# A change to a kernel

A Trainium2 kernel in Tile. Each change is traced through the code before it is run; then its result is given, and at the end why.

## The inputs

From the reference program:

~~~python
D_MODEL = 1024
BATCH = 1
SEQ = 512
DEPTH = 2
N_A = DEPTH // 2
N_B = DEPTH - N_A
GLA_HEADS = 4
GLA_QK = D_MODEL // 2
GLA_V = D_MODEL
GLA_HEAD_K = GLA_QK // GLA_HEADS
GLA_HEAD_V = GLA_V // GLA_HEADS
GATE_RANK = 16
GATE_TAU = 16.0
GLA_CHUNK = 64
GLA_IN = 2 * GLA_QK + 2 * GLA_V + GATE_RANK
SB_HEADS = 16
SB_HEAD_DIM = D_MODEL // SB_HEADS
BLOCK_Q = 128
D_FF = 4 * D_MODEL
DEEPNORM_ALPHA = (2.0 * DEPTH) ** 0.25
DEEPNORM_BETA = (8.0 * DEPTH) ** -0.25
LN_EPS = 1e-5
RMS_EPS = 1e-6
kernel_name = "yoco_gla_stickbreaking_deepnorm"
_drawn_inputs = setup_inputs
def setup_inputs(seed: int = 0) -> dict:
    key = jax.random.key(seed)
    ks = jax.random.split(key, 16)
    nrm = lambda k, shape, s: jax.random.normal(k, shape, jnp.float32) * s
    return {
        "x": nrm(ks[0], (BATCH, SEQ, D_MODEL), 1.0),
        "gla_w_in": nrm(ks[1], (N_A, D_MODEL, GLA_IN), D_MODEL ** -0.5),
        "gla_w_a2": nrm(ks[2], (N_A, GATE_RANK, GLA_QK), GATE_RANK ** -0.5),
        "gla_b_a": nrm(ks[3], (N_A, GLA_QK), 0.1),
        "gla_norm_g": 1.0 + nrm(ks[4], (N_A, GLA_HEAD_V), 0.02),
        "gla_w_o": nrm(ks[5], (N_A, GLA_V, D_MODEL), GLA_V ** -0.5 * DEEPNORM_BETA),
        "kv_w": nrm(ks[6], (D_MODEL, 2 * D_MODEL), D_MODEL ** -0.5),
        "sb_w_q": nrm(ks[7], (N_B, D_MODEL, D_MODEL), D_MODEL ** -0.5),
        "sb_w_o": nrm(ks[8], (N_B, D_MODEL, D_MODEL), D_MODEL ** -0.5 * DEEPNORM_BETA),
        "mlp_w_up": nrm(ks[9], (DEPTH, D_MODEL, D_FF), D_MODEL ** -0.5),
        "mlp_w_down": nrm(ks[10], (DEPTH, D_FF, D_MODEL), D_FF ** -0.5 * DEEPNORM_BETA),
        "ln_g": 1.0 + nrm(ks[11], (DEPTH, 2, D_MODEL), 0.02),
        "ln_b": nrm(ks[12], (DEPTH, 2, D_MODEL), 0.02),
    }
def setup_inputs(seed=0):
    import zlib
    import numpy as np
    out = dict(_drawn_inputs(seed))
    spreads = {}
    factors = {'gla_b_a': 6.289, 'gla_norm_g': 8.0}
    for name, (base, spread) in spreads.items():
        noise = np.random.default_rng([zlib.crc32(name.encode()), seed]).standard_normal(out[name].shape)
        drawn = base * np.exp(spread * noise) if base else spread * noise
        out[name] = __import__('jax').numpy.asarray(drawn.astype(out[name].dtype))
    for name, factor in factors.items():
        out[name] = (out[name] * factor).astype(out[name].dtype)
    return out
~~~

## The kernel

This version passes the check below.

~~~python
import math
from contextlib import ExitStack
import concourse.bass as bass
import concourse.tile as tile
from concourse import mybir
from concourse._compat import with_exitstack
F32 = mybir.dt.float32
F32R = mybir.dt.float32r
I32 = mybir.dt.int32
AF = mybir.ActivationFunctionType
ALU = mybir.AluOpType
P = 128
S = 512
D = 1024
NT = S // P
NK = D // P
DFF = 4096
QK = 512
HV = 256
GH = 4
RANK = 16
CH = 64
SBH = 16
DH = 64
ALPHA = 4.0 ** 0.25
LN_EPS = 1e-5
RMS_EPS = 1e-6
ZCAP = 40.0
@with_exitstack
def yoco_kernel(ctx: ExitStack, tc: tile.TileContext, x, gla_w_in, gla_w_a2, gla_b_a, gla_norm_g,
                gla_w_o, kv_w, sb_w_q, sb_w_o, mlp_w_up, mlp_w_down, ln_g, ln_b, out):
    nc = tc.nc
    x2 = x[0]
    out2 = out[0]
    w_in = gla_w_in[0]
    const = ctx.enter_context(tc.tile_pool(name="const", bufs=1))
    big = ctx.enter_context(tc.tile_pool(name="big", bufs=1))
    wts = ctx.enter_context(tc.tile_pool(name="wts", bufs=1))
    psp = ctx.enter_context(tc.tile_pool(name="psp", bufs=8, space=bass.MemoryType.PSUM))
    uid = [0]
    def nm(s):
        uid[0] += 1
        return f"{s}{uid[0]}"
    def bank():
        return psp.tile([P, 512], F32, tag="b", name=nm("ps"))
    def row_tile():
        return big.tile([P, D], F32, tag="h", bufs=4, name=nm("h"))
    def unit(dtype):
        return big.tile([P, 4, 512], dtype, tag="T", bufs=8, name=nm("T"))
    def split_piece(src, a):
        raw = wts.tile([P, 1024], F32, tag="raw", bufs=3, name=nm("raw"))
        nc.sync.dma_start(out=raw.rearrange("p (a b) -> p a b", a=a), in_=src)
        return split_tile(raw, a)
    def split_tile(raw, a):
        v = lambda w: w.rearrange("p (a b) -> p a b", a=a)
        hi = wts.tile([P, 1024], F32R, tag="hi", bufs=6, name=nm("hi"))
        nc.scalar.activation(hi, raw, AF.Copy)
        lo = wts.tile([P, 1024], F32R, tag="lo", bufs=6, name=nm("lo"))
        nc.vector.tensor_tensor(lo, raw, hi.bitcast(F32), op=ALU.subtract)
        return v(hi), v(lo)
    def block(w, r0, c0):
        return w[r0:r0 + 256, c0:c0 + 512].rearrange("(a p) c -> p a c", p=P)
    def pieces_512(w, r0, nkt, c0):
        got = []
        for kp in range(nkt // 2):
            hi, lo = split_piece(block(w, r0 + 256 * kp, c0), 2)
            got += [(hi[:, 0, :], lo[:, 0, :]), (hi[:, 1, :], lo[:, 1, :])]
        return got
    def piece_128(w, c0):
        hi, lo = split_piece(w[:, c0:c0 + 128].rearrange("(a p) c -> p a c", p=P), 8)
        return [(hi[:, k, :], lo[:, k, :]) for k in range(8)]
    def mm3(ps, a, b, first, last):
        nc.tensor.matmul(ps, lhsT=a[0], rhs=b[0], start=first, stop=False)
        nc.tensor.matmul(ps, lhsT=a[0], rhs=b[1], start=False, stop=False)
        nc.tensor.matmul(ps, lhsT=a[1], rhs=b[0], start=False, stop=last)
    def put(hi, lo, ps, keep=lambda ins: ins):
        keep(nc.scalar.activation(hi, ps, AF.Copy))
        keep(nc.vector.tensor_tensor(lo, ps, hi.bitcast(F32), op=ALU.subtract))
    class Split:
        def __init__(self, n=2):
            self.hi, self.lo = [], []
            for _ in range(n):
                self.grow()
        def grow(self):
            self.hi.append(unit(F32R))
            self.lo.append(unit(F32R))
        def k(self, kt, c0=0, cn=512):
            u, i = divmod(kt, 4)
            return self.hi[u][:, i, c0:c0 + cn], self.lo[u][:, i, c0:c0 + cn]
    def transpose_into(sp, u, t, src, **how):
        ps = bank()
        for i in range(4):
            nc.tensor.transpose(out=ps[:, 128 * i:128 * i + 128], in_=src[:, 128 * i:128 * i + 128], identity=ident)
        c = slice(128 * t, 128 * t + 128)
        put(sp.hi[u][:, :, c], sp.lo[u][:, :, c], ps.rearrange("p (a b) -> p a b", a=4), **how)
    nc.scalar.preload_act_table_set("natural_log_exp_and_others")
    def tri(pool, name, dtype, val, fill, pattern, op, mult, base=0):
        t = pool.tile([P, P], dtype, name=name)
        nc.gpsimd.memset(t, val)
        nc.gpsimd.affine_select(out=t, in_=t, pattern=pattern, compare_op=op, fill=fill, base=base,
                                channel_multiplier=mult)
        return t
    ident = tri(const, "ident", F32, 0.0, 1.0, [[-1, P]], ALU.not_equal, 1)
    mhalf = const.tile([P, GH * NT], F32, name="mhalf")
    nc.gpsimd.memset(mhalf, -0.5)
    def lnvec(l, i):
        g = const.tile([P, D], F32, tag="lng", name=nm("lng"))
        b = const.tile([P, D], F32, tag="lnb", name=nm("lnb"))
        nc.sync.dma_start(out=g, in_=ln_g[l, i].partition_broadcast(P))
        nc.sync.dma_start(out=b, in_=ln_b[l, i].partition_broadcast(P))
        return g, b
    def lncols(l, i):
        g = const.tile([P, NK], F32, tag="gcol", name=nm("gcol"))
        b = const.tile([P, NK], F32, tag="bcol", name=nm("bcol"))
        nc.sync.dma_start(out=g, in_=ln_g[l, i].rearrange("(k p) -> p k", p=P))
        nc.sync.dma_start(out=b, in_=ln_b[l, i].rearrange("(k p) -> p k", p=P))
        return g, b
    def small(n, tag):
        return const.tile([P, n], F32, tag=tag, bufs=2, name=nm(tag))
    class Rows:
        def __init__(self):
            self.h = row_tile()
            self.st = self.less = None
        def add(self, n, ps, first, last=False, op=ALU.add):
            h = self.h[:, 512 * n:512 * n + 512]
            if first:
                nc.vector.scalar_tensor_tensor(h, h, ALPHA, ps, op0=ALU.mult, op1=op)
            else:
                nc.vector.tensor_tensor(h, h, ps, op=op)
            if last:
                self.stat(n, h)
        def stat(self, n, h):
            if self.st is None:
                self.st = const.tile([P, 2, 6], F32, tag="bst", bufs=5, name=nm("bst"))
            nc.vector.bn_stats(out=self.st[:, n, :], in_=h)
        def stats(self):
            mv = small(2, "mv")
            nc.vector.bn_aggr(out=mv, in_=self.st)
            self.st = None
            ve = small(1, "ve")
            nc.vector.tensor_scalar(ve, mv[:, 1:2], LN_EPS, None, op0=ALU.add)
            rs = small(1, "rs")
            nc.gpsimd.tensor_tensor(rs, ve, mhalf[:, 0:1], op=ALU.pow)
            self.mean, self.rs = mv[:, 0:1], rs
        def centre(self):
            nc.vector.tensor_scalar(self.h, self.h, self.mean, self.rs, op0=ALU.subtract, op1=ALU.mult)
        def affine(self, vec):
            for v, op in zip(vec, (ALU.mult, ALU.add)):
                for n in range(2):
                    c = slice(512 * n, 512 * n + 512)
                    nc.vector.tensor_tensor(self.h[:, c], self.h[:, c], v[:, c], op=op)
        def stats_apart(self, work):
            room = work()
            junk = room[:, 0:D]
            total, less, squares, ve, rs = (room[:, D + 8 * i:D + 8 * i + 1] for i in range(5))
            nc.scalar.activation(junk, self.h, AF.Copy, accum_out=total)
            nc.vector.tensor_scalar(less, total, -1.0 / D, None, op0=ALU.mult)
            nc.scalar.activation(junk, self.h, AF.Square, bias=less, accum_out=squares)
            nc.vector.tensor_scalar(ve, squares, 1.0 / D, LN_EPS, op0=ALU.mult, op1=ALU.add)
            nc.gpsimd.tensor_tensor(rs, ve, mhalf[:, 0:1], op=ALU.pow)
            self.less, self.rs = less, rs
        def norm(self, vec, done, pieces):
            g, b = vec
            h = self.h
            if self.less is not None:
                first = nc.vector.scalar_tensor_tensor(h, h, self.less, g, op0=ALU.add, op1=ALU.mult)
            else:
                first = nc.vector.scalar_tensor_tensor(h, h, self.mean, g, op0=ALU.subtract, op1=ALU.mult)
            tc.keep_in_program_order(first)
            for c in pieces:
                nc.vector.scalar_tensor_tensor(h[:, c], h[:, c], self.rs, b[:, c], op0=ALU.mult, op1=ALU.add)
                done(c)
    def turn_affine(sp, u, t, src, cols, y):
        g, b = cols
        ps = bank()
        for i in range(4):
            nc.tensor.transpose(out=ps[:, 128 * i:128 * i + 128], in_=src[:, 128 * i:128 * i + 128], identity=ident)
        for i in range(4):
            k, c = 4 * u + i, slice(128 * i, 128 * i + 128)
            nc.scalar.activation(y[:, c], ps[:, c], AF.Identity, bias=b[:, k:k + 1], scale=g[:, k:k + 1])
        c = slice(128 * t, 128 * t + 128)
        put(sp.hi[u][:, :, c], sp.lo[u][:, :, c], y.rearrange("p (a b) -> p a b", a=4))
    def by_tiles(mm):
        for t in range(NT):
            mm(t)
            yield t
            if t > 0:
                yield ~(t - 1)
    def finish(steps, cols, hs, sp, work):
        def turn(t, work):
            for u in range(2):
                turn_affine(sp, u, t, hs[t].h[:, 512 * u:512 * u + 512], cols, work())
        rest = list(range(NT))
        for t in steps:
            if t < 0:
                turn(~t, work)
                rest.remove(~t)
            else:
                hs[t].stats()
                hs[t].centre()
        return [lambda work, t=t: turn(t, work) for t in rest]
    def rows(sp, t, pcs, ks):
        ps = bank()
        for i, k in enumerate(ks):
            mm3(ps, sp.k(k, 128 * t, 128), pcs[i], i == 0, i == len(ks) - 1)
        return ps
    def cols(sp, pcs, mid=None):
        ps = bank()
        for k in range(8):
            if mid:
                mid(k)
            mm3(ps, pcs[k], sp.k(k), k == 0, k == 7)
        return ps
    K8 = range(8)
    A0, A1 = slice(0, 64), slice(64, P)
    def seven(a1, a2, weights, pool, hs, fresh, norms=(), mid=None, ends=False):
        tt = nc.vector.tensor_tensor
        lo_t, hi_t = slice(0, 256), slice(256, 512)
        a11, a21, a12, a22 = a1[:, :, lo_t], a1[:, :, hi_t], a2[:, :, lo_t], a2[:, :, hi_t]
        bs = []
        def more(b, h, k, j):
            nc.gpsimd.dma_start(out=b.rearrange("p (a b) -> p a b", a=2), in_=weights(k, h, j), accum_op=ALU.add)
        for h in range(2):
            four_b = []
            for k, j, other in ((1, 1, (0, 1)), (0, 1, (0, 0)), (0, 0, None), (1, 0, None)):
                b = pool.tile([P, 1024], F32, tag="B", bufs=8, name=nm("B"))
                nc.sync.dma_start(out=b.rearrange("p (a b) -> p a b", a=2), in_=weights(k, h, j))
                if other:
                    more(b, h, *other)
                four_b.append(b)
            bs.append(four_b)
        def split_a(a):
            u = unit(F32R)
            put(u[:, :, lo_t], u[:, :, hi_t], a)
            return lambda k, s: (u[:, k, 128 * s:128 * s + 128], u[:, k, 256 + 128 * s:384 + 128 * s])
        def split_b(i):
            got = []
            for h in range(2):
                hi, lo = split_tile(bs[h][i], 2)
                got += [(hi[:, 0, :], lo[:, 0, :]), (hi[:, 1, :], lo[:, 1, :])]
            return got
        def plain_b(k, j):
            got = []
            for h in range(2):
                hi, lo = split_piece(weights(k, h, j), 2)
                got += [(hi[:, 0, :], lo[:, 0, :]), (hi[:, 1, :], lo[:, 1, :])]
            return got
        seen = set()
        ys, xs, zs = ([None, None] for _ in range(3))
        def add(s, banks, i, j, last=False):
            hs[2 * i + s].add(j, banks[s], fresh and (i, j, s) not in seen, last and 2 * i + s in norms,
                              ALU.subtract if j else ALU.add)
            seen.add((i, j, s))
        def part(s, a, b, banks, opens, closes):
            if opens:
                banks[s] = bank()
            for k in range(4):
                for x, y in ((0, 0), (0, 1), (1, 0)):
                    nc.tensor.matmul(banks[s], lhsT=a(k, s)[x], rhs=b[k][y],
                                     start=opens and (k, x, y) == (0, 0, 0),
                                     stop=closes and (k, x, y) == (3, 1, 0), skip_group_check=True)
        def product(a, b, banks, opens, closes, i, j, last=False):
            for s in range(2):
                part(s, a, b, banks, opens, closes)
                add(s, banks, i, j, last)
        s1, s2 = (lambda u: (u[:, :, lo_t], u[:, :, hi_t]))(unit(F32))
        product(split_a(a11), split_b(2), ys, True, False, 0, 0)
        second = split_a(a12), split_b(3)
        if mid:
            mid()
        minus = lambda out, a, b: nc.vector.scalar_tensor_tensor(out, a, -1.0, b, op0=ALU.mult, op1=ALU.subtract)
        tt(s2, a11, a21, op=ALU.subtract)
        seventh = split_a(s2)
        tt(s1, a22, a21, op=ALU.subtract)
        third = split_a(s1), split_b(1)
        minus(s2, s1, a11)
        for h, (b22, b12, b11, b21) in enumerate(bs):
            if ends:
                more(b11, h, 0, 1)
                more(b11, h, 1, 1)
            else:
                tt(b11, b22, b11, op=ALU.add)
        product(*second, xs, True, True, 0, 0, last=True)
        fourth = split_a(s2), split_b(2)
        product(*third, zs, True, False, 1, 1)
        minus(a12, a12, s2)
        for h, (b22, b12, b11, b21) in enumerate(bs):
            if ends:
                for k, j in ((0, 0), (0, 1), (1, 1)):
                    more(b21, h, k, j)
            else:
                tt(b21, b21, b11, op=ALU.add)
        product(*fourth, ys, False, False, 0, 1)
        p3, p7 = (split_a(a12), plain_b(1, 1)), (seventh, split_b(0))
        p4 = split_a(a22), split_b(3)
        for s in range(2):
            part(s, *p3, zs, False, True)
            add(s, zs, 0, 1, last=True)
            yield s
        for s in range(2):
            part(s, *p7, ys, False, False)
            add(s, ys, 1, 1, last=True)
            yield ~s
        for s in range(2):
            part(s, *p4, ys, False, True)
            add(s, ys, 1, 0, last=True)
            yield 2 + s
    gl = tc.tile_pool(name="gla", bufs=1, reuse_waits="tile")
    glp = gl.__enter__()
    gp = tc.tile_pool(name="gate", bufs=1, reuse_waits="tile")
    amask = tri(glp, "amask", I32, 1, 0.0, [[1, P]], ALU.is_ge, -1)
    normg = glp.tile([P, HV], F32, name="normg")
    cs = glp.tile([P, GH, S], F32, name="cs")
    ss = glp.tile([P, GH, NT], F32, name="ss")
    rstd = glp.tile([P, GH, NT], F32, name="rstd")
    gtp = gp.__enter__()
    onerow = gtp.tile([CH, 1], F32, name="onerow")
    nc.gpsimd.memset(onerow, 0.0)
    nc.gpsimd.affine_select(out=onerow, in_=onerow, pattern=[[0, 1]], compare_op=ALU.not_equal, fill=1.0,
                            base=-RANK, channel_multiplier=1)
    def gate_weights():
        wa_raw = gtp.tile([P, 8, RANK], F32, name="wa_raw")
        nc.sync.dma_start(out=wa_raw, in_=w_in[:, 2 * QK + 2 * D:].rearrange("(a p) c -> p a c", p=P))
        wa = gtp.tile([P, 8, P], F32R, name="wa")
        nc.gpsimd.memset(wa.bitcast(F32), 0.0)
        nc.scalar.activation(wa[:, :, 0:RANK], wa_raw, AF.Copy)
        nc.vector.tensor_tensor(wa[:, :, 32:32 + RANK], wa_raw, wa[:, :, 0:RANK].bitcast(F32), op=ALU.subtract)
        a2 = gtp.tile([P, QK], F32, name="a2")
        nc.gpsimd.memset(a2, 0.0)
        for o in (0, CH):
            nc.sync.dma_start(out=a2[o:o + RANK, :], in_=gla_w_a2[0])
            nc.sync.dma_start(out=a2[o + RANK:o + RANK + 1, :], in_=gla_b_a[0:1, :])
            nc.sync.dma_start(out=a2[o + 32:o + 32 + RANK, :], in_=gla_w_a2[0])
        a2_hi = gtp.tile([P, QK], F32R, name="a2_hi")
        a2_lo = gtp.tile([P, QK], F32R, name="a2_lo")
        put(a2_hi, a2_lo, a2)
        nc.sync.dma_start(out=normg, in_=gla_norm_g[0].partition_broadcast(P))
        return wa, a2_hi, a2_lo
    xs, pss = [row_tile() for _ in range(NT)], [bank() for _ in range(NT)]
    pcs = []
    xT = Split()
    vT = [(unit(F32R), unit(F32R)) for _ in range(2)]
    warm = bank()
    for i in range(9):
        nc.tensor.transpose(out=warm[:, :P], in_=ident, identity=ident)
    todo = []
    for u in range(2):
        for t in range(NT):
            nc.sync.dma_start(out=xs[t][:, 512 * u:512 * u + 512],
                              in_=x2[128 * t:128 * t + 128, 512 * u:512 * u + 512])
            if t % 2 == 0:
                trio = [wts.tile([P, 1024], dt, tag=tag, bufs=n, name=nm(tag))
                        for tag, dt, n in (("raw", F32, 3), ("hi", F32R, 6), ("lo", F32R, 6))]
            raw, hi, lo = (w[:, 512 * (t % 2):512 * (t % 2) + 512] for w in trio)
            k = 4 * u + t
            nc.sync.dma_start(out=raw, in_=w_in[128 * k:128 * k + 128, 2 * QK:2 * QK + 512])
            transpose_into(xT, u, t, xs[t][:, 512 * u:512 * u + 512], keep=tc.keep_in_program_order)
            put(hi, lo, raw, keep=tc.keep_in_program_order)
            pcs.append((hi, lo))
            if k == 5:
                wa, a2_hi, a2_lo = gate_weights()
            todo.append([(t, q) for q in range(4 * u, k)] + [(j, k) for j in range(t + 1)])
            for i in range((10, 4)[k] if k < 2 else 0):
                nc.tensor.transpose(out=warm[:, :P], in_=ident, identity=ident)
            for j, kk in todo.pop(0) if len(todo) > 1 else ():
                mm3(pss[j], xT.k(kk, 128 * j, 128), pcs[kk], kk == 0, kk == 7)
    for j, kk in todo.pop():
        mm3(pss[j], xT.k(kk, 128 * j, 128), pcs[kk], kk == 0, kk == 7)
    for t in range(NT):
        put(vT[0][0][:, t, :], vT[0][1][:, t, :], pss[t])
    gmask = gtp.tile([P, S], F32, name="gmask")
    nc.gpsimd.memset(gmask, 1.0)
    nc.gpsimd.memset(gmask.rearrange("p (c i) -> p c i", i=CH)[:, :, 0:1], 0.0)
    ps = bank()
    for k in range(8):
        xh, xl = xT.k(k)
        nc.tensor.matmul(ps, lhsT=wa[:, k, :], rhs=xh, start=(k == 0), stop=False)
        nc.tensor.matmul(ps, lhsT=wa[:, k, :], rhs=xl, start=False, stop=(k == 7))
    a1 = gtp.tile([P, S], F32R, name="a1")
    nc.scalar.activation(a1[:CH, :], ps[:CH, :], AF.Identity, bias=onerow)
    nc.vector.scalar_tensor_tensor(a1[CH:, :], ps[:CH, :], onerow, a1[:CH, :].bitcast(F32), op0=ALU.add,
                                   op1=ALU.subtract)
    pcs = pieces_512(w_in, 0, 8, 2 * QK + 512)
    for h in range(GH):
        ps = rows(xT, h, pcs, K8)
        put(vT[1][0][:, h, :], vT[1][1][:, h, :], ps)
        ps = bank()
        c = slice(128 * h, 128 * h + 128)
        nc.tensor.matmul(ps, lhsT=a2_hi[:, c], rhs=a1, start=True, stop=False)
        nc.tensor.matmul(ps, lhsT=a2_lo[:, c], rhs=a1, start=False, stop=True)
        e = gtp.tile([P, S], F32, tag="e", bufs=3, name=nm("e"))
        nc.vector.tensor_scalar(e, ps, -1.0, ZCAP, op0=ALU.mult, op1=ALU.min)
        nc.scalar.activation(e, e, AF.Exp)
        nc.scalar.activation(e, e, AF.Ln, bias=1.0)
        nc.vector.scalar_tensor_tensor(e, ps, -1.0, e, op0=ALU.mult, op1=ALU.max)
        nc.vector.tensor_tensor_scan(cs[:, h, :], gmask, e, 0.0, op0=ALU.mult, op1=ALU.add)
    os_ = [row_tile() for _ in range(NT)]
    gp.__exit__(None, None, None)
    hp = tc.tile_pool(name="heads", bufs=1, reuse_waits="tile")
    hdp = hp.__enter__()
    def g2(dtype=F32):
        return hdp.tile([P, 512], dtype, tag="g2", bufs=16, name=nm("g"))
    def halves(src, n=512):
        hi, lo = g2(F32R), g2(F32R)
        put(hi[:, :n], lo[:, :n], src[:, :n])
        return hi, lo
    c4 = lambda a: a.rearrange("p (t c i) -> p t c i", c=2, i=CH)
    class Head:
        def __init__(self, h):
            self.h = h
        def decays(self):
            h = self.h
            b = cs[:, h, :]
            b3 = b.rearrange("p (c i) -> p c i", i=CH)
            last = b3[:, :, CH - 1:CH]
            self.e1, self.e2, self.e3 = g2(), g2(), g2()
            nc.vector.tensor_tensor(self.e3.rearrange("p (c i) -> p c i", i=CH), b3,
                                    last.broadcast_to([P, 8, CH]), op=ALU.subtract)
            nc.scalar.activation(self.e2, b, AF.Exp, scale=1.0 / 16.0)
            nc.scalar.activation(self.e3, self.e3, AF.Exp, scale=1.0 / 16.0)
            nc.scalar.activation(self.e1, b, AF.Exp, scale=-1.0 / 16.0)
            dec = hdp.tile([P, NT, 2], F32, tag="dec", bufs=2, name=nm("dec"))
            nc.scalar.activation(dec.rearrange("p a (b o) -> p (a b) o", o=1), last, AF.Exp, scale=-1.0 / 16.0)
            self.dec2 = hdp.tile([P, NT, 1], F32, tag="dec2", bufs=2, name=nm("dec2"))
            nc.vector.tensor_tensor(self.dec2, dec[:, :, 0:1], dec[:, :, 1:2], op=ALU.mult)
            self.fq = hdp.tile([P, NT, 2, 1], F32, tag="fq", bufs=2, name=nm("fq"))
            self.fk = hdp.tile([P, NT, 2, 1], F32, tag="fk", bufs=2, name=nm("fk"))
            nc.gpsimd.memset(self.fq, 1.0)
            nc.gpsimd.memset(self.fk, 1.0)
            nc.gpsimd.tensor_copy(out=self.fq[:, :, 1, :], in_=dec[:, :, 0:1])
            nc.gpsimd.tensor_copy(out=self.fk[:, :, 0, :], in_=dec[:, :, 1:2])
        def keys(self):
            ps = cols(xT, piece_128(w_in, QK + 128 * self.h))
            self.kd, self.ke, self.k2 = self.e2, self.e3, g2()
            nc.vector.tensor_tensor(self.ke, ps, self.e3, op=ALU.mult)
            nc.vector.tensor_tensor(self.kd, ps, self.e2, op=ALU.mult)
            nc.vector.tensor_tensor(c4(self.k2), c4(self.ke), self.fk.broadcast_to([P, NT, 2, CH]), op=ALU.mult)
        def queries(self):
            ps = cols(xT, piece_128(w_in, 128 * self.h))
            self.qd, self.q2 = self.e1, g2()
            nc.vector.scalar_tensor_tensor(self.qd, ps, 128.0 ** -0.5, self.e1, op0=ALU.mult, op1=ALU.mult)
            nc.vector.tensor_tensor(c4(self.q2), c4(self.qd), self.fq.broadcast_to([P, NT, 2, CH]), op=ALU.mult)
            self.q2 = halves(self.q2)
        def scores(self):
            kd, qd, ke = self.kd, self.qd, self.ke
            kps = bank()
            for t in range(NT - 1):
                c = slice(128 * t, 128 * t + 128)
                nc.tensor.transpose(out=kps[:, c], in_=self.k2[:, c], identity=ident)
            self.kr = halves(kps, 384)
            aps = bank()
            for t in range(NT):
                c = slice(128 * t, 128 * t + 128)
                early, later = slice(128 * t, 128 * t + CH), slice(128 * t + CH, 128 * t + 128)
                for rows_, w, a, b in ((A0, kd, early, early), (A1, kd, later, later), (A0, ke, early, later)):
                    nc.tensor.matmul(aps[rows_, b], lhsT=w[:, a], rhs=qd[:, b], start=True, stop=True)
            att = g2()
            nc.gpsimd.memset(att, 0.0)
            for rows_, b in ((A0, slice(0, P)), (A1, slice(CH, P))):
                v = lambda w: w[rows_, :].rearrange("p (t c) -> p t c", t=NT)[:, :, b]
                nc.vector.copy_predicated(v(att), amask[rows_, b].unsqueeze(1).broadcast_to([64, NT, b.stop - b.start]),
                                          v(aps))
            self.att = halves(att)
        def outputs(self):
            h = self.h
            vc = 256 * (h % 2)
            v = lambda t: tuple(w[:, t, vc:vc + HV] for w in vT[h // 2])
            part = lambda w, t: tuple(a[:, 128 * t:128 * t + 128] for a in w)
            sts, splits = [None], [None]
            for t in range(NT - 1):
                ups = bank()[:, :HV]
                mm3(ups, part(self.kr, t), v(t), True, True)
                st = hdp.tile([P, HV], F32, tag="state", bufs=4, name=nm("state"))
                if t == 0:
                    nc.vector.tensor_copy(out=st, in_=ups)
                else:
                    nc.vector.scalar_tensor_tensor(st, sts[t], self.dec2[:, t, :], ups, op0=ALU.mult, op1=ALU.add)
                sts.append(st)
                splits.append([hdp.tile([P, HV], F32R, tag="split", bufs=6, name=nm("split")) for _ in range(2)])
                put(*splits[-1], st)
            for t in range(NT):
                ops = bank()[:, :HV]
                mm3(ops, part(self.att, t), v(t), True, t == 0)
                if t > 0:
                    mm3(ops, part(self.q2, t), splits[t], False, True)
                junk = hdp.tile([P, HV], F32, tag="junk", bufs=2, name=nm("junk"))
                nc.scalar.activation(junk, ops, AF.Square, accum_out=ss[:, h, t:t + 1])
                nc.vector.tensor_tensor(os_[t][:, HV * h:HV * h + HV], ops, normg, op=ALU.mult)
            nc.vector.tensor_scalar(ss[:, h, :], ss[:, h, :], 1.0 / HV, RMS_EPS, op0=ALU.mult, op1=ALU.add)
            nc.gpsimd.tensor_tensor(rstd[:, h, :], ss[:, h, :], mhalf[:, :NT], op=ALU.pow)
    heads = [Head(h) for h in range(GH)]
    heads[0].decays()
    heads[0].keys()
    heads[0].queries()
    for h in range(1, GH):
        heads[h].decays()
        heads[h].keys()
        heads[h - 1].scores()
        heads[h].queries()
        heads[h - 1].outputs()
    onT = []
    def gate(t, n, pcs):
        ps = rows(xT, t, pcs, K8)
        sg = sgs()
        nc.scalar.activation(sg, ps, AF.Silu)
        for j in range(2):
            h = 2 * n + j
            c = slice(HV * h, HV * h + HV)
            nc.vector.scalar_tensor_tensor(os_[t][:, c], os_[t][:, c], rstd[:, h, t:t + 1],
                                           sg[:, HV * j:HV * j + HV], op0=ALU.mult, op1=ALU.mult)
    def turn_gated(t, n):
        ps = bank()
        for i in range(4):
            c = slice(128 * i, 128 * i + 128)
            nc.tensor.transpose(out=ps[:, c], in_=os_[t][:, 512 * n + 128 * i:512 * n + 128 * i + 128], identity=ident)
        nc.scalar.activation(onT[n][:, :, 128 * t:128 * t + 128], ps.rearrange("p (a b) -> p a b", a=4), AF.Copy)
    pcs = pieces_512(w_in, 0, 8, 2 * QK + D)
    heads[3].scores()
    sgs = g2
    gate(0, 0, pcs)
    heads[3].outputs()
    hp.__exit__(None, None, None)
    op = tc.tile_pool(name="gated", bufs=1, reuse_waits="tile")
    opp = op.__enter__()
    def sgs():
        return opp.tile([P, 512], F32, tag="sg", bufs=4, name=nm("sg"))
    onT.append(unit(F32))
    for t in (1, 2, 3):
        gate(t, 0, pcs)
        turn_gated(t - 1, 0)
    pcs = pieces_512(w_in, 0, 8, 2 * QK + D + 512)
    onT.append(unit(F32))
    gate(0, 1, pcs)
    turn_gated(3, 0)
    for t in (1, 2, 3):
        gate(t, 1, pcs)
        turn_gated(t - 1, 1)
    tc.keep_in_program_order(nc.scalar.preload_act_table_set("sigmoid_and_others"))
    hs = [Rows() for _ in range(NT)]
    for t in range(NT):
        nc.sync.dma_start(out=hs[t].h, in_=x2[128 * t:128 * t + 128, :])
    vec, vcols = lnvec(0, 0), lncols(0, 0)
    steps = seven(*onT, lambda k, h, j: block(gla_w_o[0], 512 * k + 256 * h, 512 * j), opp, hs, True, norms=range(NT),
                  mid=lambda: turn_gated(3, 1), ends=True)
    hT = Split()
    late = finish(steps, vcols, hs, hT, sgs)
    op.__exit__(None, None, None)
    gl.__exit__(None, None, None)
    NG = DFF // 512
    def mlp(l, hT, late, vec, done):
        ml = tc.tile_pool(name=nm("mlp"), bufs=1, reuse_waits="tile")
        mlp_ = ml.__enter__()
        def four():
            return mlp_.tile([P, 4, 512], F32, tag="s2", bufs=3, name=nm("s2"))
        def work(n=1):
            return four()[:, 0:n, :].rearrange("p a b -> p (a b)")
        def up(g):
            pcs = pieces_512(mlp_w_up[l], 0, 8, 512 * g)
            pss = [bank() for _ in range(4)]
            for c0, cn in ((0, 256), (256, 256)) if g == 0 else ((0, 512),):
                steps = [(k, f) for k in range(6) for f in range(4)] + [(k, f) for f in range(4) for k in (6, 7)]
                for k, f in steps:
                    if g == 0 and c0 == f == 0 and (k == 5 or k == 4 and len(late) > 1):
                        late.pop(0)(work)
                    mm3(pss[f][:, c0:c0 + cn], tuple(w[:, 128 * f:128 * f + 128] for w in pcs[k]),
                        hT.k(k, c0, cn), k == 0, k == 7)
            s2 = four()
            for f in range(4):
                nc.scalar.activation(s2[:, f, :], pss[f], AF.Relu)
                if g < NG - 2 or f % 2:
                    nc.vector.tensor_tensor(s2[:, f, :], pss[f], s2[:, f, :], op=ALU.mult)
                else:
                    nc.scalar.activation(s2[:, f, :], s2[:, f, :], AF.Square)
            return s2
        def down(g, **how):
            return seven(*sq[g:g + 2], lambda k, h, j: block(mlp_w_down[l], 512 * (g + k) + 256 * h, 512 * j), mlp_,
                         hs, g == 0, **how)
        sq = [up(0), up(1)]
        for h in hs:
            h.affine(vec)
        for g in range(0, NG - 2, 2):
            sq.append(up(g + 2))
            for _ in down(g):
                pass
            sq.append(up(g + 3))
        steps = down(NG - 2, norms=range(NT) if l == 0 else (2, 3), ends=True)
        got = done(steps, work)
        ml.__exit__(None, None, None)
        return got
    h2T = Split(0)
    def done0(steps, work):
        h2T.grow()
        h2T.grow()
        return finish(steps, lncols(0, 1), hs, h2T, work)
    late = mlp(0, hT, late, vec, done0)
    sbx = tc.tile_pool(name="sb", bufs=1, reuse_waits="tile")
    sbp = sbx.__enter__()
    low = tri(sbp, "low", F32, 0.0, -1.0e30, [[-1, P]], ALU.is_gt, 1)
    begin = sbp.tile([P, 6 * P], F32, name="begin")
    nc.gpsimd.memset(begin, 0.0)
    nc.gpsimd.memset(begin[:, 511:512], 1.0)
    begins = (begin[:, 0:512], begin[:, 128:640], begin[:, 256:768])
    kls = [sbp.tile([P, 2, S], F32R, name=f"kl{i}") for i in range(2)]
    for kl in kls:
        nc.gpsimd.memset(kl[DH:P, 0, :].bitcast(F32), 0.0)
        nc.gpsimd.memset(kl[0:DH, 1, :].bitcast(F32), 0.0)
    def chain():
        return sbp.tile([P, S], F32, tag="w", bufs=6, name=nm("w"))
    vs = [unit(F32), unit(F32)]
    for n in range(2):
        pcs = pieces_512(kv_w, 0, 8, D + 512 * n)
        for t in range(NT):
            nc.scalar.activation(vs[n][:, t, :], rows(h2T, t, pcs, K8), AF.Copy)
            if late:
                late.pop(0)(chain)
    HALVES = ((A0, A1), (A1, A0))
    class Pair:
        def __init__(self, p):
            self.p = p
        def keys(self):
            ps = cols(h2T, piece_128(kv_w, P * self.p))
            self.kh = sbp.tile([P, 2, S], F32R, tag="kh", bufs=2, name=nm("kh"))
            self.kl = kls[self.p % 2]
            for a, (own, other) in enumerate(HALVES):
                nc.scalar.activation(self.kh[own, a, :], ps[own, :], AF.Copy)
                nc.vector.tensor_tensor(self.kl[own, a, :], ps[own, :], self.kh[own, a, :].bitcast(F32),
                                        op=ALU.subtract)
                nc.gpsimd.tensor_copy(out=self.kh[other, a, :], in_=self.kh[own, a, :])
        def queries(self, mid=None):
            ps = cols(h2T, piece_128(sb_w_q[0], P * self.p), mid)
            self.qs = sbp.tile([P, 2, S], F32R, tag="qs", bufs=2, name=nm("qs"))
            for a, (own, other) in enumerate(HALVES):
                nc.scalar.activation(self.qs[own, a, :], ps[own, :], AF.Copy, scale=DH ** -0.5)
                nc.vector.scalar_tensor_tensor(self.qs[other, a, :], ps[own, :], DH ** -0.5,
                                               self.qs[own, a, :].bitcast(F32), op0=ALU.mult, op1=ALU.subtract)
        def weights(self):
            self.ws = []
            for kind, segs in ((0, ((0, 3, 0),)), (1, ((0, 2, 0), (0, 0, 384))), (0, ((1, 3, 0),)),
                               (1, ((1, 2, 0), (1, 0, 384))), (2, ((0, 1, 0), (1, 1, 256)))):
                z = bank()
                for a, i, f in segs:
                    q = self.qs[:, a, P * i:P * i + P]
                    n = P * (i + 1)
                    for k, end in ((self.kh, False), (self.kl, True)):
                        nc.tensor.matmul(z[:, f:f + n], lhsT=q, rhs=k[:, a, 0:n], start=not end, stop=end)
                z4 = z.rearrange("p (b c) -> p b c", c=P)
                last = (z4[:, 3:4, :], z4[:, 2:4, :], z4[:, 1::2, :])[kind]
                nc.vector.tensor_tensor(last, last, low.unsqueeze(1).broadcast_to([P, last.shape[1], P]), op=ALU.add)
                r = sbp.tile([P, S + 1], F32, tag="r", bufs=3, name=nm("r"))
                w = chain()
                nc.gpsimd.memset(r[:, S:S + 1], 1.0)
                rb = r[:, 0:S]
                nc.scalar.activation(rb, z, AF.Sigmoid, scale=-1.0)
                nc.scalar.activation(w, z, AF.Sigmoid)
                down = rb[:, ::-1]
                nc.vector.tensor_tensor_scan(down, down, begins[kind][:, ::-1], 1.0, op0=ALU.mult, op1=ALU.max)
                (nc.vector if kind == 2 else nc.gpsimd).tensor_tensor(w, w, r[:, 1:S + 1], op=ALU.mult)
                self.ws.append((segs, w))
        def turn(self):
            self.wt = [sbp.tile([P, 13 * P], F32, tag="wt", bufs=2, name=nm("wt")) for _ in range(2)]
            for segs, w in self.ws:
                ps = bank()
                for b in range(4):
                    nc.tensor.transpose(out=ps[:, P * b:P * b + P], in_=w[:, P * b:P * b + P], identity=ident)
                for a, i, f in segs:
                    wt = self.wt[a]
                    base = wt[:, P * i:P * i + P]
                    to = bass.AP(base.tensor, base.offset, [list(base.ap[0]), [3 * P, i + 1], [1, P]])
                    nc.scalar.activation(to, ps[:, f:f + P * (i + 1)].rearrange("p (a b) -> p a b", b=P), AF.Copy)
                yield
        def outputs(self, hi, lo):
            ops = bank()
            for j in range(NT):
                n = P * (NT - j)
                for a in range(2):
                    hd = 2 * self.p + a
                    nc.tensor.matmul(ops[HALVES[a][0], P * j:512],
                                     lhsT=vs[hd // 8][:, j, DH * (hd % 8):DH * (hd % 8) + DH],
                                     rhs=self.wt[a][:, 512 * j:512 * j + n], start=(j == 0), stop=(j == NT - 1),
                                     skip_group_check=True)
            put(hi, lo, ops)
    NP = SBH // 2
    TAKE = {4: 1, 5: 1, 6: 1, 7: 1}
    pairs = [Pair(p) for p in range(NP)]
    oA = Split(1)
    parts = [(oA.hi[0][:, i, :], oA.lo[0][:, i, :]) for i in range(4)]
    vec, vcols = lnvec(0, 1), lncols(1, 0)
    pairs[0].keys()
    pairs[0].queries()
    pairs[1].keys()
    pairs[0].weights()
    pairs[1].queries()
    for p in range(NP):
        if p + 2 < NP:
            pairs[p + 2].keys()
            made = pairs[p].turn()
            pairs[p + 2].queries(lambda k: [next(made, None) for _ in range(TAKE.get(k, 0))])
            for _ in made:
                pass
        else:
            n = p - (NP - 2)
            pcs = pieces_512(sb_w_o[0], 0, 4, 512 * n)
            made = pairs[p].turn()
            for t in range(NT):
                hs[t].add(n, rows(oA, t, pcs, range(4)), True)
                for _ in range((0, 1, 2, 2)[t]):
                    next(made, None)
        if p + 1 < NP:
            pairs[p + 1].weights()
        if 1 <= p <= NT:
            hs[p - 1].affine(vec)
        if p in (4, 6):
            u = unit(F32R)
            parts += [(u[:, i, :], u[:, 2 + i, :]) for i in range(2)]
        pairs[p].outputs(*parts[p])
    pcs = [pieces_512(sb_w_o[0], 512, 4, 512 * n) for n in range(2)]
    h3T = Split()
    vec = lnvec(1, 0)
    def part2(t):
        c = slice(P * t, P * t + P)
        pss = [bank(), bank()]
        for n, k in ((0, 0), (0, 1), (0, 2), (1, 0), (0, 3), (1, 1), (1, 2), (1, 3)):
            mm3(pss[n], tuple(o[:, c] for o in parts[4 + k]), pcs[n][k], k == 0, k == 3)
        for n in range(2):
            hs[t].add(n, pss[n], False, True)
    late = finish(by_tiles(part2), vcols, hs, h3T, chain)
    sbx.__exit__(None, None, None)
    def done1(steps, work):
        vec = lnvec(1, 1)
        def store(t, c):
            nc.sync.dma_start(out=out2[128 * t:128 * t + 128, c], in_=hs[t].h[:, c])
        def norm(t):
            cuts = (0, 1024) if t < NT - 1 else (0, 512, 768, 1024)
            hs[t].norm(vec, lambda c: store(t, c), [slice(*c) for c in zip(cuts, cuts[1:])])
        for t in steps:
            if t < 0:
                norm(~t)
            elif t < 2:
                hs[t].stats_apart(lambda: work(4))
            else:
                hs[t].stats()
        norm(2)
        norm(3)
    mlp(1, h3T, late, vec, done1)
_INS = ['x', 'gla_w_in', 'gla_w_a2', 'gla_b_a', 'gla_norm_g', 'gla_w_o', 'kv_w', 'sb_w_q', 'sb_w_o',
        'mlp_w_up', 'mlp_w_down', 'ln_g', 'ln_b']
_OUTS = [((1, 512, 1024), 'float32')]
def kernel(**inputs):
    import numpy as _np
    import concourse.bacc as _bacc
    import concourse.tile as _tile
    from concourse import mybir as _mybir
    from concourse.bass_utils import run_bass_kernel_spmd as _run
    nc = _bacc.Bacc("TRN2", target_bir_lowering=False, num_devices=1)
    arrays, args = {}, []
    for name in _INS:
        a = _np.ascontiguousarray(inputs[name])
        arrays[f"in_{name}_dram"] = a
        args.append(nc.dram_tensor(f"in_{name}_dram", a.shape, _mybir.dt.from_np(a.dtype), kind="ExternalInput").ap())
    for i, (shape, dtype) in enumerate(_OUTS):
        dt = _mybir.dt.from_np(_np.dtype(dtype))
        args.append(nc.dram_tensor(f"out_{i}_dram", shape, dt, kind="ExternalOutput").ap())
    with _tile.TileContext(nc) as tc:
        yoco_kernel(tc, *args)
    r = _run(nc, [arrays], core_ids=[0])
    got = tuple(r.results[0][f"out_{i}_dram"] for i in range(len(_OUTS)))
    return got[0]
~~~

## The check

Each version is built for the chip and then run in the instruction-level simulator with its race detector on. The run must end, and the outputs must be finite and agree with the reference within bounds. A version can fail by a data race, a semaphore race, a deadlock, NaN or inf, wrong values, a read of memory that it has not written, or a refusal by the build. The simulator fills memory that was never written with NaN and refuses most reads of bytes that still belong to an earlier tile. Tile gives a tile its slot at its first write; tiles of one tag take their slots in the order in which the code first writes them, while other ready work may be reordered; a deadlock over slots is found when the kernel is built.

## Change 1, to the kernel above

~~~diff
--- before.py
+++ after.py
@@ -357,13 +357,12 @@
             transpose_into(xT, u, t, xs[t][:, 512 * u:512 * u + 512], keep=tc.keep_in_program_order)
             put(hi, lo, raw, keep=tc.keep_in_program_order)
             pcs.append((hi, lo))
-            if k == 5:
-                wa, a2_hi, a2_lo = gate_weights()
             todo.append([(t, q) for q in range(4 * u, k)] + [(j, k) for j in range(t + 1)])
             for i in range((10, 4)[k] if k < 2 else 0):
                 nc.tensor.transpose(out=warm[:, :P], in_=ident, identity=ident)
             for j, kk in todo.pop(0) if len(todo) > 1 else ():
                 mm3(pss[j], xT.k(kk, 128 * j, 128), pcs[kk], kk == 0, kk == 7)
+    wa, a2_hi, a2_lo = gate_weights()
     for j, kk in todo.pop():
         mm3(pss[j], xT.k(kk, 128 * j, 128), pcs[kk], kk == 0, kk == 7)
     for t in range(NT):
@@ -600,10 +599,6 @@
     nc.gpsimd.memset(begin, 0.0)
     nc.gpsimd.memset(begin[:, 511:512], 1.0)
     begins = (begin[:, 0:512], begin[:, 128:640], begin[:, 256:768])
-    kls = [sbp.tile([P, 2, S], F32R, name=f"kl{i}") for i in range(2)]
-    for kl in kls:
-        nc.gpsimd.memset(kl[DH:P, 0, :].bitcast(F32), 0.0)
-        nc.gpsimd.memset(kl[0:DH, 1, :].bitcast(F32), 0.0)
     def chain():
         return sbp.tile([P, S], F32, tag="w", bufs=6, name=nm("w"))
     vs = [unit(F32), unit(F32)]
@@ -617,41 +612,47 @@
     class Pair:
         def __init__(self, p):
             self.p = p
+        def part(self, tag):
+            return sbp.tile([P, S], F32R, tag=tag, bufs=2, name=nm(tag))
         def keys(self):
             ps = cols(h2T, piece_128(kv_w, P * self.p))
-            self.kh = sbp.tile([P, 2, S], F32R, tag="kh", bufs=2, name=nm("kh"))
-            self.kl = kls[self.p % 2]
-            for a, (own, other) in enumerate(HALVES):
-                nc.scalar.activation(self.kh[own, a, :], ps[own, :], AF.Copy)
-                nc.vector.tensor_tensor(self.kl[own, a, :], ps[own, :], self.kh[own, a, :].bitcast(F32),
-                                        op=ALU.subtract)
-                nc.gpsimd.tensor_copy(out=self.kh[other, a, :], in_=self.kh[own, a, :])
+            self.k = self.part("kh"), self.part("kl")
+            put(*self.k, ps)
         def queries(self, mid=None):
             ps = cols(h2T, piece_128(sb_w_q[0], P * self.p), mid)
-            self.qs = sbp.tile([P, 2, S], F32R, tag="qs", bufs=2, name=nm("qs"))
-            for a, (own, other) in enumerate(HALVES):
-                nc.scalar.activation(self.qs[own, a, :], ps[own, :], AF.Copy, scale=DH ** -0.5)
-                nc.vector.scalar_tensor_tensor(self.qs[other, a, :], ps[own, :], DH ** -0.5,
-                                               self.qs[own, a, :].bitcast(F32), op0=ALU.mult, op1=ALU.subtract)
+            self.q = qh, ql = self.part("qh"), self.part("ql")
+            nc.scalar.activation(qh, ps, AF.Copy, scale=DH ** -0.5)
+            nc.vector.scalar_tensor_tensor(ql, ps, DH ** -0.5, qh.bitcast(F32), op0=ALU.mult, op1=ALU.subtract)
+        def scores(self):
+            zs = [bank() for _ in range(6)]
+            for i, b, f in ((3, 0, 0), (2, 2, 0), (0, 2, 384), (1, 4, 0)):
+                n = P * (i + 1)
+                for x, y in ((0, 0), (0, 1), (1, 0)):
+                    for a, (own, _) in enumerate(HALVES):
+                        at = slice(f + 256 * a * (i == 1), f + n + 256 * a * (i == 1))
+                        nc.tensor.matmul(zs[b + a][:, at], lhsT=self.q[x][own, P * i:P * i + P],
+                                         rhs=self.k[y][own, 0:n], start=(x + y == 0), stop=(x == 1),
+                                         skip_group_check=True)
+            return zs
         def weights(self):
             self.ws = []
-            for kind, segs in ((0, ((0, 3, 0),)), (1, ((0, 2, 0), (0, 0, 384))), (0, ((1, 3, 0),)),
-                               (1, ((1, 2, 0), (1, 0, 384))), (2, ((0, 1, 0), (1, 1, 256)))):
-                z = bank()
-                for a, i, f in segs:
-                    q = self.qs[:, a, P * i:P * i + P]
-                    n = P * (i + 1)
-                    for k, end in ((self.kh, False), (self.kl, True)):
-                        nc.tensor.matmul(z[:, f:f + n], lhsT=q, rhs=k[:, a, 0:n], start=not end, stop=end)
-                z4 = z.rearrange("p (b c) -> p b c", c=P)
-                last = (z4[:, 3:4, :], z4[:, 2:4, :], z4[:, 1::2, :])[kind]
-                nc.vector.tensor_tensor(last, last, low.unsqueeze(1).broadcast_to([P, last.shape[1], P]), op=ALU.add)
+            zs = self.scores()
+            for kind, segs, banks in ((0, ((0, 3, 0),), (0,)), (0, ((1, 3, 0),), (1,)), (1, ((0, 2, 0), (0, 0, 384)), (2,)),
+                                      (1, ((1, 2, 0), (1, 0, 384)), (3,)), (2, ((0, 1, 0), (1, 1, 256)), (4, 5))):
+                n = S // len(banks)
+                views = [(slice(n * i, n * i + n), zs[b][:, n * i:n * i + n]) for i, b in enumerate(banks)]
+                for _, z in views:
+                    z4 = z.rearrange("p (b c) -> p b c", c=P)
+                    last = z4[:, (slice(3, 4), slice(2, 4), slice(1, 2))[kind], :]
+                    nc.vector.tensor_tensor(last, last, low.unsqueeze(1).broadcast_to([P, last.shape[1], P]),
+                                            op=ALU.add)
                 r = sbp.tile([P, S + 1], F32, tag="r", bufs=3, name=nm("r"))
                 w = chain()
                 nc.gpsimd.memset(r[:, S:S + 1], 1.0)
                 rb = r[:, 0:S]
-                nc.scalar.activation(rb, z, AF.Sigmoid, scale=-1.0)
-                nc.scalar.activation(w, z, AF.Sigmoid)
+                for at, z in views:
+                    nc.scalar.activation(rb[:, at], z, AF.Sigmoid, scale=-1.0)
+                    nc.scalar.activation(w[:, at], z, AF.Sigmoid)
                 down = rb[:, ::-1]
                 nc.vector.tensor_tensor_scan(down, down, begins[kind][:, ::-1], 1.0, op0=ALU.mult, op1=ALU.max)
                 (nc.vector if kind == 2 else nc.gpsimd).tensor_tensor(w, w, r[:, 1:S + 1], op=ALU.mult)
@@ -680,7 +681,7 @@
                                      skip_group_check=True)
             put(hi, lo, ops)
     NP = SBH // 2
-    TAKE = {4: 1, 5: 1, 6: 1, 7: 1}
+    TAKE = {4: 2, 5: 1, 6: 1, 7: 1}
     pairs = [Pair(p) for p in range(NP)]
     oA = Split(1)
     parts = [(oA.hi[0][:, i, :], oA.lo[0][:, i, :]) for i in range(4)]
@@ -695,15 +696,13 @@
             pairs[p + 2].keys()
             made = pairs[p].turn()
             pairs[p + 2].queries(lambda k: [next(made, None) for _ in range(TAKE.get(k, 0))])
-            for _ in made:
-                pass
         else:
             n = p - (NP - 2)
             pcs = pieces_512(sb_w_o[0], 0, 4, 512 * n)
             made = pairs[p].turn()
             for t in range(NT):
                 hs[t].add(n, rows(oA, t, pcs, range(4)), True)
-                for _ in range((0, 1, 2, 2)[t]):
+                for _ in range(((0, 1, 2, 2), (1, 1, 2, 1))[n][t]):
                     next(made, None)
         if p + 1 < NP:
             pairs[p + 1].weights()
~~~

### Trace

1. The hunks in order.
- `gate_weights()` moves from trip k == 5 to after the x/w_in loop. It touches `gtp` tiles `wa_raw`, `wa`, `a2`, `a2_hi`, `a2_lo`, and the `glp` tile `normg`.
- `kls` and its two memsets are removed.
- `keys` and `queries` use [128, 512] F32R tiles, tags kh, kl, qh, ql, bufs=2.
- New `scores` takes six `bank()` tiles (tag "b", 8 slots) and issues 64-row matmuls.
- `weights` reorders its entries and reads through `views`.
- `TAKE[4]` becomes 2 and the drain loop `for _ in made` is removed.
- The tail counts for n = 1 become (1, 1, 2, 1).

2. `gate_weights`. The first read of `wa` is `matmul(ps, lhsT=wa[:, k, :] ...)`, traced after the new call. `a2_hi` and `a2_lo` are read later still, and `normg` is read in `Head.outputs`. The function takes no tile of tag raw, hi, lo or b, so slot order is unchanged. Every reader follows its writer.

3. Removing `kls`. The memsets zeroed the other head's half for a K=128 contraction. Now `put(*self.k, ps)` writes all 128 partitions and 512 columns of kh and kl from the `cols` bank, and `qh`, `ql` are written whole. No unwritten byte is read. The removed GpSimd copies carried only the edges kh own to kh other, which nothing reads any more. Each VectorE op has one PSUM input (`ps`) and one SBUF input, both from partition 0.

4. Arithmetic. Partitions 0-63 of the bank hold head 2p and partitions 64-127 hold head 2p+1. With `own` = A0 or A1, the three (x, y) trips give qh·kh + qh·kl + ql·kh over 64 rows. The earlier form gave (qh+ql)·kh + qh·kl, which is the same three terms. `lhsT` is [64, 128], `rhs` is [64, n], both start at partition 0 or both at 64, and the output covers 128 partitions with n at most 512.

5. Banks and columns in `scores`:
- i=3, n=512: zs[0] (a=0) and zs[1] (a=1), columns 0:512.
- i=2, n=384: zs[2] and zs[3], columns 0:384.
- i=0, n=128, f=384: zs[2] and zs[3], columns 384:512.
- i=1, n=256: zs[4] columns 0:256, zs[5] columns 256:512.

Do two row tiles write one bank? The Trainium skill, PSUM — Partial Sum Buffer, states that writes from different row tiles into one bank must not overlap. `zs[b + a]` with b in {0, 2, 4} sends a=0 to even tiles and a=1 to odd tiles. Each tile sees one row tile, and live tiles hold distinct banks.

6. Slot reuse across row tiles. A slot last written by one row group can next be written by the other. The new tile's first write waits for the earlier tile's release, which follows its ScalarE or VectorE readers, and those waited for the earlier matmuls. The order runs through the readers.

7. Written-bits. `start=(x + y == 0)` falls on the first of three matmuls per group and `stop=(x == 1)` on the third. The a=0 and a=1 groups interleave but sit in different banks. In zs[2] the i=0 start clears the bits of the whole bank. The i=2 group has issued all three matmuls before that. The Trainium skill, TensorE: Matmul & The Clock Gate, states that matmuls start and end in program order. Only bits are cleared, so columns 0:384 keep their sums.

8. Reads in `weights`. For kinds 0 and 1, n=512 and the view is the whole bank, fully written per step 5. `last` is block 3 for kind 0, the diagonal for i=3. For kind 1 it is blocks 2:4, the diagonals of i=2 and i=0. For kind 2, n=256 and the views are zs[4][:, 0:256] and zs[5][:, 256:512], exactly the written columns. `z4` has two blocks, and `slice(1, 2)` picks columns 128:256 and 384:512, the diagonals for i=1. The unwritten halves of zs[4] and zs[5] are never read. The two views fill `rb[:, 0:256]`, `rb[:, 256:512]` and the same ranges of `w` before the scan reads `rb`.

9. Entry order. Each entry keeps its `segs` with its bank: (1,3,0) with zs[1], head a=1; (0,2,0),(0,0,384) with zs[2]; (1,2,0),(1,0,384) with zs[3]. `begins[kind]` depends on kind alone. `turn` places data by `segs`, so the reordering writes the same `wt` ranges.

10. Is `turn` exhausted without the drain? It yields once after each of 5 entries, so 5 calls to `next` issue all its work. `TAKE` sums to 2+1+1+1 = 5, called at k = 4..7 in `cols`. For p=6, (0,1,2,2) sums to 5. For p=7, (1,1,2,1) sums to 5. All `wt` writes are traced before `outputs`.

11. PSUM slots. At `pairs[0].weights()` the banks from keys 0, queries 0 and keys 1 have readers traced earlier, needing only fresh SBUF slots. `vs` and `late` banks are likewise consumed. The six zs are first written in order 0,1,2,3,4,5, and 6 is at most 8. Even with fewer free slots, zs[0] and zs[1] drain through `weights` without needing a later bank, because each turn of the loop reads only its own banks.

12. Draining zs needs r (3 slots) and w (6 slots). Each r is released after its final multiply. `weights(0)` takes 5 w slots. In trip p=0, `turn(0)` reads all five during `queries(2)`, before `weights(1)` is traced. `turn(0)` takes one bank per entry while the `queries` bank is open, so 2 banks are held plus whatever is draining. For p=3, `turn(3)` again precedes `weights(4)`. For p=6, `turn(6)` precedes `weights(7)`, and p=7 has no `weights`. `wt` (2 slots) of pair p−1 is released by `outputs(p−1)`, traced a trip earlier. No wait for these slots points at later-traced work.

13. Slots for kh, kl, qh, ql. `keys(p+2)` takes the slot of pair p. Its last reader is `scores(p)`, traced before the loop for p=0 and in trip p−1 otherwise. `queries(p+2)` behaves the same way. Pair p+1 holds the other slot until `weights(p+1)`. Two slots suffice for p=0 (tiles 1, 2) through p=5 (tiles 6, 7).

14. Space in `sbp`. Before: kh 2×4 KiB, kls 2×4 KiB, qs 2×4 KiB, 24 KiB. After: four tags × 2 × 2 KiB, 16 KiB. The pool shrinks by 8 KiB.

15. Legality of the new matmul form. It is float32r with K=64 at start partition 64 and an output from partition 0. The row position matches the operands' start partition, one of 0/32/64/96. Whether float32r has a further restriction under row tiling, the Trainium skill does not say. The builder's check is not printed, so this stays open as a risk of refusal.

16. Weighing. No printed line gives a race, an unwritten read, a slot cycle or a wrong index. The riskiest new access is the pair of concurrent row-tile matmuls, kept in separate banks by `zs[b + a]`. Next is the half-written zs[4] and zs[5], read only through `zs[b][:, n * i:n * i + n]`. The open risk is a build refusal of row-tiled float32r. The forecast is a pass.

Verdict before the run: it passes the check (chance of passing: 82 in 100).

### Result

The version passed the check.

## Why change 1 passed

A near version failed with a data race:

~~~text
PsumBankConflict: PSUM bank conflict (core 0): PE WRITE(ps842_5014) and the earlier PE WRITE(ps842_5014) both use PSUM bank 1, partitions 0-31, and nothing orders them: the earlier instruction is PE instruction #2911 and engine PE is only synchronized with PE instructions through #2875. PSUM collision: two Tensor Engine matmuls from different row tiles (stationary operands at SBUF partitions 64 and 0, tiling mode 64x128) write the same PSUM bank quadrant (partitions 0-127 and 0-127) without ordering. The PE array runs different row tiles of one tiling mode concurrently; on trn2 this is NRT error 1004 (PSUM_COLLISION) at 4 or more fp32 columns per matmul and silently wrong sums at 1-2 columns [cut]
~~~

From that version to this one:

~~~diff
--- before.py
+++ after.py
@@ -625,28 +625,33 @@
             nc.vector.scalar_tensor_tensor(ql, ps, DH ** -0.5, qh.bitcast(F32), op0=ALU.mult, op1=ALU.subtract)
         def scores(self):
-            zs = [bank() for _ in range(5)]
-            for steps in (((0, 3, 0, 0), (1, 3, 2, 0)), ((0, 2, 1, 0), (1, 1, 4, 256)), ((0, 1, 4, 0), (1, 2, 3, 0)),
-                          ((0, 0, 1, 384), (1, 0, 3, 384))):
+            zs = [bank() for _ in range(6)]
+            for i, b, f in ((3, 0, 0), (2, 2, 0), (0, 2, 384), (1, 4, 0)):
+                n = P * (i + 1)
                 for x, y in ((0, 0), (0, 1), (1, 0)):
-                    for a, i, b, f in steps:
-                        own = HALVES[a][0]
-                        n = P * (i + 1)
-                        nc.tensor.matmul(zs[b][:, f:f + n], lhsT=self.q[x][own, P * i:P * i + P], rhs=self.k[y][own, 0:n],
-                                         start=(x + y == 0), stop=(x == 1), skip_group_check=True)
+                    for a, (own, _) in enumerate(HALVES):
+                        at = slice(f + 256 * a * (i == 1), f + n + 256 * a * (i == 1))
+                        nc.tensor.matmul(zs[b + a][:, at], lhsT=self.q[x][own, P * i:P * i + P],
+                                         rhs=self.k[y][own, 0:n], start=(x + y == 0), stop=(x == 1),
+                                         skip_group_check=True)
             return zs
         def weights(self):
             self.ws = []
             zs = self.scores()
-            for z, (kind, segs) in zip(zs, ((0, ((0, 3, 0),)), (1, ((0, 2, 0), (0, 0, 384))), (0, ((1, 3, 0),)),
-                                            (1, ((1, 2, 0), (1, 0, 384))), (2, ((0, 1, 0), (1, 1, 256))))):
-                z4 = z.rearrange("p (b c) -> p b c", c=P)
-                last = (z4[:, 3:4, :], z4[:, 2:4, :], z4[:, 1::2, :])[kind]
-                nc.vector.tensor_tensor(last, last, low.unsqueeze(1).broadcast_to([P, last.shape[1], P]), op=ALU.add)
+            for kind, segs, banks in ((0, ((0, 3, 0),), (0,)), (0, ((1, 3, 0),), (1,)), (1, ((0, 2, 0), (0, 0, 384)), (2,)),
+                                      (1, ((1, 2, 0), (1, 0, 384)), (3,)), (2, ((0, 1, 0), (1, 1, 256)), (4, 5))):
+                n = S // len(banks)
+                views = [(slice(n * i, n * i + n), zs[b][:, n * i:n * i + n]) for i, b in enumerate(banks)]
+                for _, z in views:
+                    z4 = z.rearrange("p (b c) -> p b c", c=P)
+                    last = z4[:, (slice(3, 4), slice(2, 4), slice(1, 2))[kind], :]
+                    nc.vector.tensor_tensor(last, last, low.unsqueeze(1).broadcast_to([P, last.shape[1], P]),
+                                            op=ALU.add)
                 r = sbp.tile([P, S + 1], F32, tag="r", bufs=3, name=nm("r"))
                 w = chain()
                 nc.gpsimd.memset(r[:, S:S + 1], 1.0)
                 rb = r[:, 0:S]
-                nc.scalar.activation(rb, z, AF.Sigmoid, scale=-1.0)
-                nc.scalar.activation(w, z, AF.Sigmoid)
+                for at, z in views:
+                    nc.scalar.activation(rb[:, at], z, AF.Sigmoid, scale=-1.0)
+                    nc.scalar.activation(w[:, at], z, AF.Sigmoid)
                 down = rb[:, ::-1]
                 nc.vector.tensor_tensor_scan(down, down, begins[kind][:, ::-1], 1.0, op0=ALU.mult, op1=ALU.max)
~~~

The change most easily breaks in `scores`, where the two heads of a pair become two 64-row tiles: `own` starts at partition 0 or 64, and the output covers all 128 partitions. The rule comes from the Trainium skill, PSUM — Partial Sum Buffer: matmuls from different row tiles of one tiling mode must not write one bank × quadrant unordered. The near version's message states the same rule.

In the near version the steps `(1, 1, 4, 256)` and `(0, 1, 4, 0)` sent head a=1 and then head a=0 into `zs[4]`. Its other four tiles each took one head. The message names one tile written twice, `ps842_5014`, with stationary operands at partitions 64 and 0; that tile is `zs[4]`, the only one that the printed lines write from both start partitions. Disjoint columns, 256:512 and 0:256, did not separate the writes.

The version that passed takes six banks and writes `zs[b + a]` with b in 0, 2, 4, so even tiles see only a=0 and odd tiles only a=1. `weights` follows with banks `(4, 5)` and reads `zs[b][:, n * i:n * i + n]` with n = 256, exactly the written halves.

The kernel before the change packed both heads into one bank safely because those matmuls contracted over all 128 partitions, one row tile. On the chip: not run.

The trace in hindsight. Step 5 decided it: listing banks per head showed that `zs[b + a]` gives each tile one row tile, which avoids the conflict that the near version met in a shared tile. Step 8 closed the half-written `zs[4]` and `zs[5]`, and step 10's sums recount to 5, 5 and 5. One statement in step 2 is inexact: `gate_weights` itself reads `wa[:, :, 0:RANK]` and `a2_hi` in its subtractions before the matmuls do, but after writing them, so the step's conclusion stands.

Step 15 left the builder's unprinted check open; the pass shows that the build accepts float32r matmuls with 64 rows starting at partition 64. The pass also settles the slot arguments of steps 11 to 13 for this build, and step 6's ordering of reused banks in the simulator only.

To carry over. When a change turns 128-row matmuls into 64-row ones whose operands start at partitions 0 and 64, list the PSUM tile that each row tile writes and check that no bank × quadrant receives both unordered in one tiling mode, even at disjoint columns. After splitting a bank in two, check that the readers take only the columns written in each.
